# A change to a kernel

A Trainium2 kernel in Tile. Each change is traced through the code before it is run; then its result is given, and at the end why.

## The inputs

From the reference program:

~~~python
D_MODEL = 1024
BATCH = 1
SEQ = 512
DEPTH = 2
CONV_CH = 512
N_HEADS = 8
HEAD_DIM = 64
ATTN_CH = N_HEADS * HEAD_DIM
D_MIX = CONV_CH + ATTN_CH
D_IN = 2 * CONV_CH + 3 * ATTN_CH
CONV_K = 31
GRID_W = 64
WIN_R = 8
WIN_C = 16
Q_CB = 16
N_CB = GRID_W // Q_CB
BAND_C = Q_CB + WIN_C
D_FF = 2816
N_EXPERTS = 8
TOP_K = 2
D_FF_EXPERT = 3584
MOE_BLK = 128
N_DENSE = (DEPTH + 1) // 2
N_MOE = DEPTH // 2
D_PLE = 256
LN_EPS = 1e-5
DEEPNORM_ALPHA = (2.0 * DEPTH) ** 0.25
DEEPNORM_BETA = (8.0 * DEPTH) ** -0.25
kernel_name = "hybrid_conformer_natten_moe_deepnorm_encoder"
_drawn_inputs = setup_inputs
def setup_inputs(seed: int = 0) -> dict:
    key = jax.random.key(seed)
    ks = jax.random.split(key, 32)
    f32 = jnp.float32
    nrm = lambda k, shape, s: jax.random.normal(k, shape, f32) * s
    gain = lambda k, shape: 1.0 + 0.02 * jax.random.normal(k, shape, f32)
    return {
        "x": jax.random.normal(ks[0], (BATCH, SEQ, D_MODEL), f32),
        "p": jax.random.normal(ks[1], (DEPTH, BATCH, SEQ, D_PLE), f32),
        "ln_in_g": gain(ks[2], (D_MODEL,)),
        "ln_in_b": nrm(ks[3], (D_MODEL,), 0.02),
        "w_in": nrm(ks[4], (DEPTH, D_MODEL, D_IN), D_MODEL ** -0.5),
        "b_in": nrm(ks[5], (DEPTH, D_IN), 0.02),
        "conv_w": nrm(ks[6], (DEPTH, CONV_K, CONV_CH), CONV_K ** -0.5),
        "conv_b": nrm(ks[7], (DEPTH, CONV_CH), 0.02),
        "conv_ln_g": gain(ks[8], (DEPTH, CONV_CH)),
        "conv_ln_b": nrm(ks[9], (DEPTH, CONV_CH), 0.02),
        "rpb": nrm(ks[10], (DEPTH, N_HEADS, 2 * WIN_R - 1, 2 * WIN_C - 1), 0.02),
        "w_out": nrm(ks[11], (DEPTH, D_MIX, D_MODEL), D_MIX ** -0.5 * DEEPNORM_BETA),
        "b_out": nrm(ks[12], (DEPTH, D_MODEL), 0.02),
        "ln1_g": gain(ks[13], (DEPTH, D_MODEL)),
        "ln1_b": nrm(ks[14], (DEPTH, D_MODEL), 0.02),
        "ffn_w1": nrm(ks[15], (N_DENSE, D_MODEL, D_FF), D_MODEL ** -0.5),
        "ffn_w3": nrm(ks[16], (N_DENSE, D_MODEL, D_FF), D_MODEL ** -0.5),
        "ffn_w2": nrm(ks[17], (N_DENSE, D_FF, D_MODEL), D_FF ** -0.5 * DEEPNORM_BETA),
        "w_router": nrm(ks[18], (N_MOE, D_MODEL, N_EXPERTS), D_MODEL ** -0.5),
        "moe_w1": nrm(ks[19], (N_MOE, N_EXPERTS, D_MODEL, D_FF_EXPERT), D_MODEL ** -0.5),
        "moe_w3": nrm(ks[20], (N_MOE, N_EXPERTS, D_MODEL, D_FF_EXPERT), D_MODEL ** -0.5),
        "moe_w2": nrm(ks[21], (N_MOE, N_EXPERTS, D_FF_EXPERT, D_MODEL), D_FF_EXPERT ** -0.5 * DEEPNORM_BETA),
        "ple_w": nrm(ks[22], (DEPTH, D_PLE, D_MODEL), D_PLE ** -0.5 * DEEPNORM_BETA),
        "ple_gate_w": nrm(ks[23], (DEPTH, D_MODEL, D_MODEL), D_MODEL ** -0.5),
        "ple_gate_b": nrm(ks[24], (DEPTH, D_MODEL), 0.02),
        "ln2_g": gain(ks[25], (DEPTH, D_MODEL)),
        "ln2_b": nrm(ks[26], (DEPTH, D_MODEL), 0.02),
    }
def setup_inputs(seed=0):
    import zlib
    import numpy as np
    out = dict(_drawn_inputs(seed))
    spreads = {}
    factors = {'b_in': 6.306,
     'conv_b': 4.451,
     'conv_ln_g': 4.884,
     'conv_ln_b': 6.48,
     'rpb': 52.245,
     'ple_gate_b': 24.908,
     'b_out': 3.021}
    for name, (base, spread) in spreads.items():
        noise = np.random.default_rng([zlib.crc32(name.encode()), seed]).standard_normal(out[name].shape)
        drawn = base * np.exp(spread * noise) if base else spread * noise
        out[name] = __import__('jax').numpy.asarray(drawn.astype(out[name].dtype))
    for name, factor in factors.items():
        out[name] = (out[name] * factor).astype(out[name].dtype)
    return out
~~~

## The kernel

This version passes the check below. Parts that the changes do not touch are left out, as marked.

~~~python
from contextlib import ExitStack
import numpy as np
import concourse.bass as bass
import concourse.tile as tile
from concourse import mybir
from concourse._compat import with_exitstack
from concourse.masks import make_identity
F32 = mybir.dt.float32
F32R = mybir.dt.float32r
F16 = mybir.dt.float16
I32 = mybir.dt.int32
U32 = mybir.dt.uint32
AF = mybir.ActivationFunctionType
OP = mybir.AluOpType
AX = mybir.AxisListType
PSUM = bass.MemoryType.PSUM
DRAM = bass.MemoryType.DRAM
P = 128
T = 512
TB = T // P
D = 1024
KD = D // P
DEPTH = 2
CH = 512
CB = CH // P
NH = 8
KW = 31
GW = 64
ROWS = T // GW
QC = 16
BAND = 32
NCB = GW // QC
BAND0 = [min(max(j * QC - 8, 0), GW - BAND) for j in range(NCB)]
DFF = 2816
FB = DFF // P
DPLE = 256
NE = 8
FE = 3584
EPS = 1e-5
ALPHA = (2.0 * DEPTH) ** 0.25
NEG = -1.0e30
C_BIN, C_CW, C_CB, C_CG, C_CLB, C_L1G, C_L1B, C_L2G, C_L2B, C_N = 0, 20, 144, 148, 152, 156, 164, 172, 180, 188
RANKS = (0, 1, 2, 3, 7, 6, 5, 4)
LEVELS = (tuple(range(128, 513, 32)), (128, 160, 192, 256, 320, 384, 448, 512), (64, 128, 160, 192, 256, 352), (64, 128, 160, 192, 256),
          (64, 96, 128), (64, 96, 128, 160), (64, 96, 128, 160, 192), (64, 96, 128, 160, 192, 256))
NL = max(len(l) for l in LEVELS)
NB = max(len(l) for l in LEVELS[4:])
def _possible(p, a, b):
    low = LEVELS[p][a - 1] + 1 if a else 0
    low = max(low, LEVELS[4 + p][b - 1] + 1 if b else 0)
    if p == 0:
        low = max(low, 2 * T // NE)
    need = LEVELS[4 + p][b - 1] + 1 if b else 0
    return low <= LEVELS[p][a] and (p + 1) * low + (NE - 2 * p - 1) * need <= 2 * T and (p > 0 or low + (NE - 1) * LEVELS[p][a] >= 2 * T)
@with_exitstack
def encoder_kernel(ctx: ExitStack, tc: tile.TileContext, A: dict, out: bass.AP, dbg=None):
    nc = tc.nc
    dbg = dbg or {}
    stop = dbg.get("stop", "")
    const = ctx.enter_context(tc.tile_pool(name="const", bufs=1))
    small = ctx.enter_context(tc.tile_pool(name="small", bufs=4))
    res = ctx.enter_context(tc.tile_pool(name="res", bufs=1))
    wraw = ctx.enter_context(tc.tile_pool(name="wraw", bufs=3))
    mpool = ctx.enter_context(tc.tile_pool(name="mpool", bufs=2))
    psum = ctx.enter_context(tc.tile_pool(name="psum", bufs=6, space=PSUM))
    dram = ctx.enter_context(tc.tile_pool(name="dram", bufs=1, space=DRAM))
    def mm_tile(shape=None):
        return psum.tile(shape or [P, 512], F32, tag="mm", name="mm", bufs=6)
    def tp_tile(shape=None):
        return psum.tile(shape or [P, 4, P], F32, tag="tp", name="tp", bufs=2)
    R = [res.tile([P, D], F32, name=f"R{t}") for t in range(TB)]
    cols = const.tile([P, DEPTH * C_N + 16], F32, name="cols")
    nc.scalar.dma_start(cols, A["cols"])
    def load_x(tb):
        nc.sync.dma_start(R[tb], A["x"][0, tb * P:(tb + 1) * P, :])
    load_x(0)
    ident = const.tile([P, P], F32, name="ident")
    make_identity(nc, ident)
    onesm = const.tile([P, P], F32, name="onesm")
    nc.vector.memset(onesm, 1.0 / CH)
    neghalf = const.tile([P, 4], F32, name="neghalf")
    nc.gpsimd.memset(neghalf, -0.5)
    def col(i, base, k=0):
        c = i * C_N + base + k
        return cols[:, c:c + 1]
    def bcast_row(dst, row):
        n = row.shape[-1]
        nc.sync.dma_start(dst, bass.AP(tensor=row.tensor, offset=row.offset, ap=[[0, P], [1, n]]))
    def split(hi, lo, src, eng=None):
        nc.scalar.activation(hi, src, AF.Copy)
        (eng or nc.vector).tensor_tensor(lo, src, hi.bitcast(F32), op=OP.subtract)
    def mm3(o, lh, ll, rh, rl, start, stop):
        nc.tensor.matmul(o, lhsT=lh, rhs=rh, start=start, stop=False)
        nc.tensor.matmul(o, lhsT=lh, rhs=rl, start=False, stop=False)
        nc.tensor.matmul(o, lhsT=ll, rhs=rh, start=False, stop=stop)
    dense = ExitStack()
    whl = dense.enter_context(tc.tile_pool(name="whl", bufs=3))
    tpool = dense.enter_context(tc.tile_pool(name="tpool", bufs=2))
    def hunit():
        return tpool.tile([P, 2, 4, T], F32R, tag="T", name="T")
    def unit():
        return mpool.tile([P, 2, 4, T], F32R, tag="M", name="M")
    def kslice(w, r0, nk, c0, n):
        return w[r0:r0 + nk * P, c0:c0 + n].rearrange("(k p) c -> p k c", p=P)
    class Stream:
        def __init__(self):
            self.specs, self.ready = [], []
        def add(self, a, b, *pieces):
            self.specs.append((a, b, pieces))
        def issue(self, eng=None, hi_eng=None):
            if not self.specs:
                return
            hi, lo = whl.tile([P, 2048], F32R, tag="hi", name="hi"), whl.tile([P, 2048], F32R, tag="lo", name="lo")
            w, low = self.load(self.specs.pop(0), hi, lo, hi_eng)
            self.ready.append(w)
            if eng is False:
                return low
            low(eng)
        def load(self, spec, hi, lo, hi_eng=None):
            a, b, pieces = spec
            raw = wraw.tile([P, 2048], F32, tag="raw", name="raw")[:, :a * b].rearrange("p (a b) -> p a b", b=b)
# ... lines 122 to 127 left out
            else:
                hi_eng.tensor_copy(hi, raw)
            def low(eng=None, part=slice(None)):
                (eng or nc.vector).tensor_tensor(lo[:, part], raw[:, part], hi[:, part].bitcast(F32), op=OP.subtract)
            return (hi, lo), low
        def next(self):
            return self.ready.pop(0)
    st = Stream()
    FG = ((0, 8), (8, 8), (16, 6))
# ... lines 137 to 156 left out
    class LayerNorm:
        def __init__(self, work, gcol, bcol, hT, bufs=3, full=2):
            self.work, self.gcol, self.bcol, self.hT, self.xn, self.st, self.bufs, self.full = work, gcol, bcol, hT, {}, {}, bufs, full
        def stats(self, tb):
            x = R[tb]
            s6 = small.tile([P, 2, 6], F32, name="s6")
            for h in range(2):
                nc.vector.bn_stats(s6[:, h], x[:, h * 512:(h + 1) * 512])
            mv = small.tile([P, 2], F32, name="mv")
            nc.vector.bn_aggr(mv, s6)
            ve = small.tile([P, 1], F32, name="ve")
            nc.vector.tensor_scalar(ve, mv[:, 1:2], EPS, None, op0=OP.add)
            rs = small.tile([P, 1], F32, name="rs")
            nc.gpsimd.tensor_tensor(rs, ve, neghalf[:, :1], op=OP.pow)
            nm = small.tile([P, 1], F32, name="nmr")
            nc.gpsimd.tensor_scalar(nm, mv[:, 0:1], -1.0, rs, op0=OP.mult, op1=OP.mult)
            self.st[tb] = rs, nm
        def apply(self, tb):
            rs, nm = self.st.pop(tb)
            xn = self.work.tile([P, D], F32, name="xn", tag="w4k", bufs=self.bufs)
            nc.scalar.activation(xn, R[tb], AF.Identity, scale=rs, bias=nm)
            self.xn[tb] = xn
        def rows(self, g, b, extra=None):
            self.rg = self.work.tile([P, D], F32, name="rg", tag="rg", bufs=1)
            self.rb = self.work.tile([P, D], F32, name="rb", tag="rb", bufs=1)
            bcast_row(self.rg, g)
            bcast_row(self.rb, b)
            if extra is not None:
                bo = self.work.tile([P, D], F32, name="bo", tag="bo", bufs=1)
                bcast_row(bo, extra)
                nc.gpsimd.tensor_scalar(self.rg, self.rg, ALPHA, 0.0, op0=OP.mult, op1=OP.add)
                nc.gpsimd.tensor_scalar(self.rb, self.rb, ALPHA, 0.0, op0=OP.mult, op1=OP.add)
                nc.gpsimd.tensor_tensor(self.rb, self.rb, bo, op=OP.add)
        def update(self, tb):
            nc.gpsimd.tensor_tensor(R[tb], self.xn[tb], self.rg, op=OP.mult)
            nc.gpsimd.tensor_tensor(R[tb], R[tb], self.rb, op=OP.add)
        def turn(self, tb, nxt=None):
# ... lines 194 to 201 left out
            for h in range(2):
                full = self.work.tile([P, 4, P], F32, name="full", tag="w2k", bufs=self.full)
# ... lines 204 to 212 left out
    def tok_block(ps, tb, un, k0, nk, w, start, stop):
        uh, ul = un[:, 0], un[:, 1]
        ts = slice(tb * P, (tb + 1) * P)
        for k in range(nk):
            mm3(ps, uh[:, k0 + k, ts], ul[:, k0 + k, ts], w[0][:, k], w[1][:, k], start and k == 0, stop and k == nk - 1)
    def pair_chunks():
        a, b = st.next(), st.next()
        return a, b
    def half_blocks(hT, done, before={}, eng=None):
        pss = [mm_tile() for _ in range(TB)]
        for h in range(2):
# ... lines 224 to 233 left out
    def value_blocks(hT, w, within, after):
        pss = []
        for tb in range(TB):
            ps = mm_tile()
            for h in range(2):
                tok_block(ps, tb, hT[h], 0, 4, w[h], h == 0, h == 1)
                (after if h else within).get(tb, lambda: None)()
            pss.append(ps)
        return pss
    def proj_phase(i, hT, vps):
        with ExitStack() as es:
            ap = es.enter_context(tc.tile_pool(name=f"attn{i}", bufs=1))
            vd = dram.tile([T, CH], F32, name=f"vd{i}")
            vb = ap.tile([P, CH], F32, name="vb", tag="u", bufs=3)
            bcast_row(vb, A["b_in"][i, 2048:2560])
            for tb in range(TB):
                vt = ap.tile([P, CH], F32, name="vt", tag="w2k", bufs=4)
                nc.vector.tensor_tensor(vt, vps[tb], vb, op=OP.add)
                nc.sync.dma_start(vd[tb * P:(tb + 1) * P, :], vt)
            hbias = ap.tile([P, 8], F32, name="hbias")
            nc.vector.tensor_scalar(hbias, cols[:, i * C_N:i * C_N + 8], 0.5, None, op0=OP.mult)
            acc = [ap.tile([P, T], F32, name=f"acc{c}") for c in range(CB)]
            acc2 = ap.tile([P, T], F32, name="part3")
# ... lines 257 to 261 left out
            def load_v(hp):
                v = ap.tile([P, NCB, 2, P], F32, name="v", bufs=2)
                for j in range(NCB):
                    for ih in range(2):
                        src = vd[:, :].rearrange("(r c) n -> r c n", c=GW)[ih * 4:ih * 4 + 4, BAND0[j]:BAND0[j] + BAND, hp * P:(hp + 1) * P]
                        nc.sync.dma_start(v[:, j, ih], src)
                vb_hp[hp] = v
            class Tile:
                pass
            def load_bias(t):
                t.E = ap.tile([P, 2, 256], F32, name="E", bufs=2)
                nc.sync.dma_start(t.E, A["bias"][i, t.hp, t.j])
            def stage_a(t):
# ... lines 275 to 277 left out
                t.S = ap.tile([P, 2, 256], F32, name="S", bufs=3)
                mx = small.tile([P, 2], F32, name="mx")
                sm = small.tile([P, 2], F32, name="sm")
# ... lines 281 to 287 left out
                nm = small.tile([P, 2], F32, name="nm")
# ... lines 289 to 292 left out
            def stage_b(t):
                pt = tp_tile()
                for s in range(2):
                    for ih in range(2):
                        nc.tensor.transpose(pt[:, 2 * s + ih], t.S[:, s, ih * P:(ih + 1) * P], ident)
                t.pT = ap.tile([P, 4, P], F32, name="pT", bufs=2)
                nc.scalar.activation(t.pT, pt, AF.Copy)
                t.rc = small.tile([P, 2], F32, name="rc")
                nc.vector.reciprocal(t.rc, t.sm)
            def stage_c(t):
                po = mm_tile([P, 2, 64])
                for s in range(2):
                    for ih in range(2):
                        nc.tensor.matmul(po[:, s], lhsT=t.pT[:, 2 * s + ih], rhs=vb_hp[t.hp][:, t.j, ih, s * 64:(s + 1) * 64],
                                         start=ih == 0, stop=ih == 1)
                t.o = ap.tile([P, 2, 64], F32, name="o", bufs=2)
                nc.vector.tensor_tensor(t.o, po, t.rc[:, :, None].to_broadcast([P, 2, 64]), op=OP.mult)
            def stage_d(t):
                pt = tp_tile([P, P])
                nc.tensor.transpose(pt, t.o.rearrange("p a b -> p (a b)"), ident)
                pv = pt.rearrange("p (r c) -> p r c", c=QC)
                mh = ma_h[:, t.hp].rearrange("p (r c) -> p r c", c=GW)[:, :, t.j * QC:(t.j + 1) * QC]
                ml = ma_l[:, t.hp].rearrange("p (r c) -> p r c", c=GW)[:, :, t.j * QC:(t.j + 1) * QC]
                nc.scalar.activation(mh, pv, AF.Copy)
                nc.vector.tensor_tensor(ml, pv, mh.bitcast(F32), op=OP.subtract)
            def slot(main=None, light=False):
                for t in list(pipe):
                    t.age += 1
# ... lines 321 to 335 left out
                if ready:
# ... lines 337 to 340 left out
                    if ready:
                        load_bias(ready[0])
            def hblock(w, c0, evac):
                o = mm_tile()
                def half(h):
                    def f():
                        th, tl = hT[h][:, 0], hT[h][:, 1]
                        for q in range(4):
                            k = 4 * h + q
                            mm3(o, w[0][:, k, c0:c0 + P], w[1][:, k, c0:c0 + P], th[:, q], tl[:, q], k == 0, k == KD - 1)
                        if h:
                            evac(o)
                    return f
                for h in range(2):
                    slot(half(h), light=c0 == 0)
            def glu(cb):
                w = st.next()
                st.issue(nc.gpsimd)
                at = ap.tile([P, T], F32, name="at", tag="w2k", bufs=4)
                tg = ap.tile([P, T], F32, name="tg", tag="w2k", bufs=4)
                u = ap.tile([P, T + 30], F32, name="u", tag="u", bufs=3)
# ... lines 362 to 369 left out
                def tap_v(t):
                    nc.vector.scalar_tensor_tensor(out=y, in0=u[:, t:t + T], scalar=cw(t), in1=y, op0=OP.mult, op1=OP.add)
                def tap_p(t, y):
                    tm = ap.tile([P, T], F32, name="tm", tag="w2k", bufs=4)
                    nc.scalar.activation(tm, u[:, t:t + T], AF.Copy, scale=cw(t))
                    nc.gpsimd.tensor_tensor(y, y, tm, op=OP.add)
# ... lines 376 to 382 left out
            def qkproj(hp):
# ... lines 384 to 386 left out
                q = ap.tile([P, T], F32, name="q", bufs=1)
                k = ap.tile([P, T], F32, name="k", bufs=1)
# ... lines 389 to 404 left out
            def part(ch, tbs, hps):
                def f():
                    for tb in tbs:
                        if pso[ch][tb] is None:
                            pso[ch][tb] = mm_tile()
                        ts = slice(tb * P, (tb + 1) * P)
                        for hp in hps:
                            mm3(pso[ch][tb], ma_h[:, hp, ts], ma_l[:, hp, ts], wo[ch][0][:, hp], wo[ch][1][:, hp], hp == 0, False)
                return f
# ... lines 414 to 427 left out
            for cb in range(CB):
                nc.vector.tensor_tensor(acc[cb], acc[cb], pm, op=OP.subtract)
                sq = ap.tile([P, T], F32, name="sq", tag="w2k", bufs=4)
# ... lines 431 to 438 left out
            ve = small.tile([P, 4], F32, name="ve4")
            nc.vector.tensor_scalar(ve, pvr, EPS, None, op0=OP.add)
            rs = small.tile([P, 4], F32, name="rs4")
# ... lines 442 to 462 left out
            def attn_block(tb):
                part(1, (tb,), range(4))()
            def conv_block(tb):
                tok_block(pso[1][tb], tb, mixc, 0, 4, wc, False, True)
                add_res(1, tb, pso[1][tb])
        return attn_block, conv_block
    def add_res(ch, tb, ps):
        x = R[tb][:, ch * 512:(ch + 1) * 512]
        nc.vector.tensor_tensor(x, x, ps, op=OP.add)
    class Ple:
        def __init__(self, work, i, hT, bufs):
            self.work, self.i, self.hT = work, i, hT
            pr = work.tile([P, TB, DPLE], F32, name="pr", tag="w4k", bufs=bufs)
            nc.sync.dma_start(pr, A["p"][i, 0].rearrange("(t p) c -> p t c", p=P))
            self.u = work.tile([P, 2, 4, T], F32R, name="U", tag="U", bufs=1)
            self.pT, self.wp = self.u[:, :, 0:2], self.u[:, :, 2:4]
            for k in range(2):
                pt = tp_tile()
                for tb in range(TB):
                    nc.tensor.transpose(pt[:, tb], pr[:, tb, k * P:(k + 1) * P], ident)
                v = pt.rearrange("p a b -> p (a b)")
                nc.scalar.activation(self.pT[:, 0, k], v, AF.Copy)
                nc.vector.tensor_tensor(self.pT[:, 1, k], v, self.pT[:, 0, k].bitcast(F32), op=OP.subtract)
            self.gb = work.tile([P, D], F32, name="gb", tag="bo", bufs=1)
            bcast_row(self.gb, A["ple_gate_b"][i])
        def half(self, ch):
            raw = wraw.tile([P, 2048], F32, tag="raw", name="raw")[:, :1024].rearrange("p (a b) -> p a b", b=512)
            nc.sync.dma_start(raw, kslice(A["ple_w"][self.i], 0, 2, ch * 512, 512))
            split(self.wp[:, 0], self.wp[:, 1], raw)
        def emb(self, tb):
            ts = slice(tb * P, (tb + 1) * P)
            pp = mm_tile()
            for k in range(2):
                mm3(pp, self.pT[:, 0, k, ts], self.pT[:, 1, k, ts], self.wp[:, 0, k], self.wp[:, 1, k], k == 0, k == 1)
            self.pp[tb] = pp
        def done(self, ch):
            cs = slice(ch * 512, (ch + 1) * 512)
            self.pp = {}
            def f(tb, ps):
                if tb not in self.pp:
                    self.emb(tb)
                z = self.work.tile([P, 512], F32, name="z", tag="w2k", bufs=2)
                nc.vector.tensor_tensor(z, ps, self.gb[:, cs], op=OP.add)
                nc.scalar.activation(z, z, AF.Sigmoid)
                nc.vector.tensor_tensor(z, z, self.pp[tb], op=OP.mult)
                nc.vector.scalar_tensor_tensor(out=R[tb][:, cs], in0=R[tb][:, cs], scalar=ALPHA, in1=z, op0=OP.mult, op1=OP.add)
            return f
    def ffn(work, hT):
        for g, (f0, nf) in enumerate(FG):
            gs = [unit() for _ in range((nf + 3) // 4)]
            for f in range(f0, f0 + nf):
# ... lines 514 to 525 left out
                s1 = work.tile([P, T], F32, name="s1", tag="w2k", bufs=2)
# ... lines 527 to 530 left out
            for ch in range(2):
                if f0 == 16 and ch == 1:
                    break
                if f0 == 16:
                    u = work.tile([P, 2, 4, T], F32R, name="U", tag="U", bufs=1)
# ... lines 536 to 548 left out
        def block(tb):
            ps = mm_tile()
            tok_block(ps, tb, gs[0], 0, 4, w[0], True, False)
            tok_block(ps, tb, gs[1], 0, 2, w[1], False, True)
            add_res(1, tb, ps)
        return block, first
    def dump():
        for tb in range(TB):
            nc.sync.dma_start(out[tb * P:(tb + 1) * P, :], R[tb])
    slot = const.tile([P, TB, NE], F32, name="slot")
    gates = const.tile([P, TB, NE, 2], F16, name="gates")
    dest = const.tile([P, TB, 2], I32, name="dest")
    arm = const.tile([P, NE], I32, name="arm")
    first = const.tile([P, NE], I32, name="first")
    order = const.tile([P, NE], I32, name="order")
    ydram = dram.tile([4 * T, D], F32, name="ydram")
    WS, XS, GS = 1024.0, 16.0, 1024.0
    class Route:
        def __init__(self, rt):
            self.rt = rt
            self.iota8 = self.tile("iota8", NE)
            nc.gpsimd.iota(self.iota8, pattern=[[1, NE]], base=0, channel_multiplier=0, allow_small_or_imprecise_dtypes=True)
            self.before, self.ones = self.tile("before", P), self.tile("ones", P)
            nc.gpsimd.memset(self.before, 1.0)
            nc.gpsimd.affine_select(out=self.before, in_=self.before, pattern=[[1, P]], compare_op=OP.is_gt, fill=0.0, base=0, channel_multiplier=-1)
            nc.gpsimd.memset(self.ones, 1.0)
            self.wr = self.tile("wr", KD, NE)
            nc.sync.dma_start(self.wr.rearrange("p k e -> p (k e)"), A["router"])
            self.levels = self.tile("levels", 2 * NE * NL + NE)
            nc.sync.dma_start(self.levels, A["levels"])
        def tile(self, name, *shape):
            return self.rt.tile([P, *shape], F32, name=name)
        def choice(self, hT):
# ... lines 582 to 588 left out
            ls, v8, f8 = self.tile("ls", TB, NE), self.tile("v8", TB, 8), self.tile("f8", TB, 8)
            i8 = self.rt.tile([P, TB, 8], U32, name="i8")
# ... lines 591 to 595 left out
            self.oh = oh = self.tile("oh", TB, 2, NE)
            wide = [P, TB, 2, NE]
            nc.vector.tensor_tensor(oh, self.iota8[:, None, None, :].to_broadcast(wide), f8[:, :, :2, None].to_broadcast(wide), op=OP.is_equal)
            self.sel = self.tile("sel", TB, NE)
            nc.vector.tensor_tensor(self.sel, oh[:, :, 0], oh[:, :, 1], op=OP.add)
            ed, es = self.tile("ed", TB, 2), self.tile("es", TB, 1)
# ... lines 602 to 604 left out
        def places(self):
# ... lines 606 to 611 left out
            pos = self.tile("pos", TB + 1, NE)
            nc.vector.tensor_copy(pos, pp)
            cnt, pos = pos[:, TB], pos[:, :TB]
            key, oh8, rank = self.tile("key", NE), self.tile("oh8", NE, NE), self.tile("rank", NE)
# ... lines 616 to 620 left out
            pm = self.tile("pm", TB, NE, NE)
            def permute(dst, src, back=False):
                nc.vector.tensor_tensor(pm[:, 0], oh8.rearrange("p r e -> p e r") if back else oh8, across(src), op=OP.mult)
                nc.vector.tensor_reduce(dst, pm[:, 0], axis=AX.X, op=OP.add)
            def permute4(dst, src):
                wide = [P, TB, NE, NE]
                nc.vector.tensor_tensor(pm, oh8[:, None].to_broadcast(wide), src[:, :, None, :].to_broadcast(wide), op=OP.mult)
                nc.vector.tensor_reduce(dst, pm, axis=AX.X, op=OP.add)
            cr, orf = self.tile("cr", NE), self.tile("orf", NE)
# ... lines 630 to 632 left out
            gt, af, pad = self.tile("gt", NE, NL), self.tile("af", NE), self.tile("pad", NE)
            th, wd = (self.levels[:, q * NE * NL:(q + 1) * NE * NL].rearrange("p (e l) -> p e l", l=NL) for q in range(2))
            nc.vector.tensor_tensor(gt, cr[:, :, None].to_broadcast([P, NE, NL]), th, op=OP.is_gt)
            nc.vector.tensor_reduce(af, gt, axis=AX.X, op=OP.add)
            nc.vector.scalar_tensor_tensor(out=af[:, :4], in0=af[:, :4], scalar=float(NB), in1=af[:, 4:], op0=OP.mult, op1=OP.add)
            nc.vector.tensor_scalar(af[:, :4], af[:, :4], -float(NB + 1), None, op0=OP.add)
            nc.vector.tensor_copy(arm, af)
            sl = self.tile("sl", TB, NE)
            nc.vector.scalar_tensor_tensor(out=sl, in0=pos, scalar=1.0, in1=self.sel, op0=OP.add, op1=OP.mult)
            permute4(slot, sl)
            nc.vector.tensor_scalar(slot, slot, -1.0, None, op0=OP.add)
            er, g2 = self.tile("er", TB, 1), self.tile("g2", TB, 2, NE)
            nc.vector.tensor_reduce(self.es[:, :, 0], self.ed, axis=AX.X, op=OP.add)
            nc.vector.reciprocal(er, self.es)
            nc.vector.scalar_tensor_tensor(out=self.ed, in0=self.ed, scalar=GS, in1=er.to_broadcast([P, TB, 2]), op0=OP.mult, op1=OP.mult)
            nc.vector.tensor_tensor(g2, self.oh, self.ed[:, :, :, None].to_broadcast([P, TB, 2, NE]), op=OP.mult)
            nc.vector.tensor_tensor(sl, g2[:, :, 0], g2[:, :, 1], op=OP.add)
            gp = self.tile("gp", TB, NE)
# ... lines 651 to 655 left out
            start, base, df = self.tile("start", NE), self.tile("base", NE), self.tile("df", TB, 2)
# ... lines 657 to 665 left out
    def state16(un, tb):
        h16 = un.rearrange("p a b c -> p (a b c)").bitcast(F16).rearrange("p (s t d) -> p s t d", s=2, t=TB)
        hi, lo = h16[:, 0, tb], h16[:, 1, tb]
        nc.scalar.activation(hi, R[tb], AF.Copy, scale=XS)
        nc.vector.scalar_tensor_tensor(out=lo, in0=R[tb], scalar=XS, in1=hi, op0=OP.mult, op1=OP.subtract)
        return h16
    def moe(mo, h16):
        nf = FE // P
        iota = mo.tile([P, T], F16, name="iota")
        nc.gpsimd.iota(iota, pattern=[[1, T]], base=0, channel_multiplier=0, allow_small_or_imprecise_dtypes=True)
        more = unit().rearrange("p a b c -> p a (b c)").bitcast(F32)
        SP, POOL = mybir.EngineType.SP, mybir.EngineType.Pool
        class Expert:
            def __init__(self, r, n):
                self.r, self.n = r, n
            def specs(self):
                e = bass.ds(exps[self.r], 1)
                for f in range(nf):
                    yield KD, A["w13"][e, f]
                for d in range(4):
                    for q in range(4):
                        yield 7, A["w2"][e, 4 * d + q]
            def slots(self, S):
                n, self.S = self.n, S
                for tb in range(TB):
                    nc.vector.tensor_scalar(self.S[:, tb], iota[:, :n], slot[:, tb, self.r:self.r + 1], None, op0=OP.is_equal)
            def gather(self, X):
                n, S, self.X = self.n, self.S, X
                g = min(KD, 1 << ((512 // n).bit_length() - 1))
                for s in range(2):
                    for k0 in range(0, KD, g):
                        px = mm_tile([P, g, n])
                        for k in range(g):
                            for tb in range(TB):
                                nc.tensor.matmul(px[:, k], lhsT=h16[:, s, tb, (k0 + k) * P:(k0 + k + 1) * P], rhs=S[:, tb],
                                                 start=tb == 0, stop=tb == TB - 1)
                        if s == 0:
                            nc.scalar.activation(X[:, s, k0:k0 + g], px, AF.Copy)
                        else:
                            nc.vector.tensor_copy(X[:, s, k0:k0 + g], px)
            def weights(self):
                n = self.n
                self.gc = mo.tile([P, 4], F32, name="gc", bufs=4)
                pg = tp_tile([P, 4, 2])
                cuts = [(b, min(P, n - b)) for b in range(0, n, P)]
                for b, m in cuts:
                    for tb in range(TB):
                        nc.tensor.matmul(pg[:m, b // P], lhsT=self.S[:, tb, b:b + m], rhs=gates[:, tb, self.r], start=tb == 0, stop=tb == TB - 1)
                for b, m in cuts:
                    nc.vector.tensor_reduce(self.gc[:m, b // P:b // P + 1], pg[:m, b // P], axis=AX.X, op=OP.add)
            def mmf(self, o, w, k, c, x, start, stop):
                cs = slice(c * P, (c + 1) * P)
                nc.tensor.matmul(o, lhsT=w[0][:, k, cs], rhs=x[0], start=start, stop=False)
                nc.tensor.matmul(o, lhsT=w[0][:, k, cs], rhs=x[1], start=False, stop=False)
                nc.tensor.matmul(o, lhsT=w[1][:, k, cs], rhs=x[0], start=False, stop=stop)
            def step(self, j, w):
                n, X, G = self.n, self.X, self.G
                if j < nf:
                    ps = [mm_tile([P, n]) for _ in range(2)]
                    for c in range(2):
                        for k in range(KD):
                            self.mmf(ps[c], w, k, c, (X[:, 0, k], X[:, 1, k]), k == 0, k == KD - 1)
                    sil = mo.tile([P, T], F32, name="sil", bufs=2)[:, :n]
                    def gated():
                        nc.scalar.activation(sil, ps[0], AF.Silu, scale=1.0 / (WS * XS))
                        nc.vector.scalar_tensor_tensor(out=sil, in0=ps[1], scalar=1.0 / WS, in1=sil, op0=OP.mult, op1=OP.mult)
                    def after():
                        nc.scalar.activation(G[:, 0, j], sil, AF.Copy)
                        nc.gpsimd.tensor_tensor(G[:, 1, j], sil, G[:, 0, j], op=OP.subtract)
                    return [gated, after]
                d, q = divmod(j - nf, 4)
                if q == 0:
                    self.ps = [mm_tile([P, n]) for _ in range(2)]
                ps = self.ps
                for c in range(2):
                    for k in range(7):
                        f = 7 * q + k
                        self.mmf(ps[c], w, k, c, (G[:, 0, f], G[:, 1, f]), f == 0, f == nf - 1)
                if q < 3:
                    return []
                yT = []
                def after():
                    for c in range(2):
                        y = mo.tile([P, T], F32, name="yT", bufs=4)[:, :n]
                        nc.scalar.activation(y, ps[c], AF.Copy, scale=1.0 / (WS * XS * GS))
                        yT.append(y)
                def rows(b):
                    m = min(P, n - b)
                    pt = tp_tile([P, 256])
                    for c in range(2):
                        nc.tensor.transpose(pt[:m, c * P:(c + 1) * P], yT[c][:, b:b + m], ident)
                    Y = mo.tile([P, 256], F32, name="Y", bufs=4)
                    nc.vector.tensor_scalar(Y[:m], pt[:m], self.gc[:m, b // P:b // P + 1], None, op0=OP.mult)
                    eng, row = (nc.sync, rows_sp) if self.r % 4 == 3 and d == 3 else (nc.gpsimd, rowv)
                    eng.dma_start(ydram[bass.ds(row[self.r] + b, m), d * 256:(d + 1) * 256], Y[:m])
                return [after] + [lambda b=b: rows(b) for b in range(0, n, P)]
        def group(*xs):
            if not xs:
                return
            nt = sum(x.n for x in xs)
            todo, js = [], [list(x.specs()) for x in xs]
            for j in range(len(js[0])):
                for x, sp in zip(xs, js):
                    todo.append((x, j) + sp[j])
            ready, count = [], [0]
            def issue():
                if not todo:
                    return
                x, j, a, src = todo.pop(0)
                m = count[0] % 5
                count[0] += 1
                raw = (wraw.tile([P, 2048], F32, tag="raw", name="raw") if m < 3 else more[:, m - 3])[:, :a * 256]
                nc.sync.dma_start(raw, src.rearrange("e p n -> p (e n)"))
                hi = mo.tile([P, 2048], F16, name="whi", bufs=3)[:, :a * 256]
                lo = mo.tile([P, 2048], F16, name="wlo", bufs=3)[:, :a * 256]
                nc.scalar.activation(hi, raw, AF.Copy, scale=WS)
                nc.vector.scalar_tensor_tensor(out=lo, in0=raw, scalar=WS, in1=hi, op0=OP.mult, op1=OP.subtract)
                ready.append((x, j, [v.rearrange("p (a b) -> p a b", b=256) for v in (hi, lo)]))
            S = mo.tile([P, TB, nt], F16, name="S")
            b = 0
            for x in xs:
                x.slots(S[:, :, b:b + x.n])
                b += x.n
            issue()
            X = mo.tile([P, 2, KD, nt], F16, name="X")
            G = mo.tile([P, 2, nf, nt], F16, name="G")
            b = 0
            for x in xs:
                x.G = G[:, :, :, b:b + x.n]
                x.gather(X[:, :, :, b:b + x.n])
                b += x.n
            issue()
            for x in xs:
                x.weights()
            late = []
            while ready:
                issue()
                x, j, w = ready.pop(0)
                now = x.step(j, w)
                if late:
                    late.pop(0)()
                if now:
                    now.pop(0)()
                late += now
            for f in late:
                f()
        exps = [nc.values_load(order[0:1, r:r + 1], engines=[SP], min_val=0, max_val=NE - 1) for r in range(NE)]
        rowv = [nc.values_load(first[0:1, r:r + 1], engines=[POOL], min_val=0, max_val=3 * T) for r in range(NE)]
        rows_sp = {r: nc.values_load(first[0:1, r:r + 1], engines=[SP], min_val=0, max_val=3 * T) for r in (3, 7)}
        for p in range(4):
            v = nc.values_load(arm[0:1, p:p + 1], min_val=0, max_val=len(LEVELS[p]) * NB - 1)
            for i, _ in enumerate(tc.Switch(v, len(LEVELS[p]) * NB)):
                a, b = divmod(i, NB)
                if b < len(LEVELS[4 + p]) and _possible(p, a, b) and ("only" not in dbg or (p, a, b) in dbg["only"]):
                    group(Expert(p, LEVELS[p][a]), Expert(4 + p, LEVELS[4 + p][b]))
    def finish(work):
        gb = wraw.tile([P, 2048], F32, tag="raw", name="raw")
        gr, br = gb[:, :D], gb[:, D:]
        bcast_row(gr, A["ln2_g"][1])
        bcast_row(br, A["ln2_b"][1])
        for t2 in range(0, TB, 2):
            for s in range(2):
                for tb in (t2, t2 + 1):
                    nc.gpsimd.indirect_dma_start(out=R[tb], out_offset=None, in_=ydram[:, :],
                                                 in_offset=bass.IndirectOffsetOnAxis(ap=dest[:, tb, s:s + 1], axis=0), compute_op=OP.add)
        ln = LayerNorm(work, None, None, None, bufs=4)
        for tb in range(TB + 1):
            if tb < TB:
                ln.stats(tb)
                ln.apply(tb)
                if tb == 2:
                    nc.gpsimd.tensor_tensor(ln.xn[1], ln.xn[1], gr, op=OP.mult)
            if tb:
                x = ln.xn[tb - 1]
                if tb != 2:
                    nc.vector.tensor_tensor(x, x, gr, op=OP.mult)
                nc.vector.tensor_tensor(x, x, br, op=OP.add)
                nc.sync.dma_start(out[(tb - 1) * P:tb * P, :], x)
    dense.enter_context(tc.manual_schedule())
    hT = [hunit(), hunit()]
    with tc.tile_pool(name="ln0", bufs=1) as work:
# ... lines 847 to 850 left out
        low = st.issue(False, hi_eng=nc.vector)
# ... lines 852 to 859 left out
        def third():
            ln.stats(3)
            ln.turn(2, 3)
            ln.rows(A["ln_in_g"], A["ln_in_b"], A["b_out"][0])
        def rest():
            st.issue()
            for tb in range(TB):
                ln.update(tb)
        def second():
            ln.turn(1)
            ln.stats(2)
            ln.apply(2)
        vps = value_blocks(hT, pair_chunks(), {0: second, 1: third, 2: lambda: ln.turn(3)}, {2: rest, 3: st.issue})
    for i in range(DEPTH):
        moe_layer = i % 2 == 1
        attn_block, conv_block = proj_phase(i, hT, vps)
        with tc.tile_pool(name=f"mid{i}", bufs=1) as work:
# ... lines 877 to 902 left out
            def third():
                ln.turn(TB - 1)
                ple.emb(1)
            def placed(tb, ps):
                if moe_layer:
                    h16[0] = state16(h16[1], tb)
                done(tb, ps)
                if moe_layer and tb == 0:
                    rt.choice(hT)
                if moe_layer and tb == 2:
                    rt.places()
# ... lines 914 to 917 left out
            if i == 0:
                zero = work.tile([P, D], F32, name="xn", tag="w4k", bufs=4)
# ... lines 920 to 934 left out
                def rest():
                    ln.turn(TB - 1)
                    for tb in range(TB):
                        ln.update(tb)
                    st.issue()
# ... lines 940 to 948 left out
    with tc.manual_schedule():
        with tc.tile_pool(name="moe", bufs=1) as mo:
            moe(mo, h16[0])
        with tc.tile_pool(name="fin", bufs=1) as work:
            finish(work)
def _cols(x, n):
    return np.ascontiguousarray(x.reshape(n, P).T)
def _host(inputs):
# ... lines 957 to 969 left out
    a = {"cols": np.ascontiguousarray(np.concatenate(parts, axis=1)),
         "levels": np.tile(np.concatenate([levels.ravel(), np.array(RANKS, np.float32)]), (P, 1))}
# ... lines 972 to 998 left out
_RAW = ["x", "p", "ln_in_g", "ln_in_b", "w_in", "b_in", "w_out", "b_out", "ln1_g", "ln1_b", "ffn_w1", "ffn_w3", "ffn_w2",
        "ple_w", "ple_gate_w", "ple_gate_b", "ln2_g", "ln2_b"]
def kernel(**inputs):
# ... lines 1002 to 1006 left out
    aps = {n: nc.dram_tensor(f"in_{n}_dram", a.shape, mybir.dt.from_np(a.dtype), kind="ExternalInput").ap()
           for n, a in host.items()}
    o = nc.dram_tensor("out_0_dram", (1, T, D), F32, kind="ExternalOutput").ap()
# ... lines 1010 to 1014 left out
~~~

## The check

Each version is built for the chip and then run in the instruction-level simulator with its race detector on. The run must end, and the outputs must be finite and agree with the reference within bounds. A version can fail by a data race, a semaphore race, a deadlock, NaN or inf, wrong values, a read of memory that it has not written, or a refusal by the build. The simulator fills memory that was never written with NaN and refuses most reads of bytes that still belong to an earlier tile. Tile gives a tile its slot at its first write; tiles of one tag take their slots in the order in which the code first writes them, while other ready work may be reordered; a deadlock over slots is found when the kernel is built.

## Change 1, to the kernel above

~~~diff
--- before.py
+++ after.py
@@ -40,18 +40,23 @@
 ALPHA = (2.0 * DEPTH) ** 0.25
 NEG = -1.0e30
 C_BIN, C_CW, C_CB, C_CG, C_CLB, C_L1G, C_L1B, C_L2G, C_L2B, C_N = 0, 20, 144, 148, 152, 156, 164, 172, 180, 188
-RANKS = (0, 1, 2, 3, 7, 6, 5, 4)
-LEVELS = (tuple(range(128, 513, 32)), (128, 160, 192, 256, 320, 384, 448, 512), (64, 128, 160, 192, 256, 352), (64, 128, 160, 192, 256),
-          (64, 96, 128), (64, 96, 128, 160), (64, 96, 128, 160, 192), (64, 96, 128, 160, 192, 256))
+RANKS = (0, 1, 2, 7, 6, 5, 4, 3)
+LEVELS = ((128, 160, 192, 224, 256, 288, 320, 352, 384, 416, 448, 480, 512), (128, 160, 176, 192, 224, 256, 320, 384, 448, 512),
+          (64, 96, 128, 144, 160, 176, 192, 256, 352), (64, 96, 128), (64, 96, 128, 160), (64, 108, 136, 176), (64, 96, 128, 160, 208), (64, 96, 128, 160, 192, 256))
+NCH = 44
+UNITS = ((0, 3, 0, 15), (0, 4, 15, 28), (0, 5, 28, 44), (1, 6, 0, 44), (2, 7, 0, 44))
 NL = max(len(l) for l in LEVELS)
-NB = max(len(l) for l in LEVELS[4:])
-def _possible(p, a, b):
-    low = LEVELS[p][a - 1] + 1 if a else 0
-    low = max(low, LEVELS[4 + p][b - 1] + 1 if b else 0)
-    if p == 0:
-        low = max(low, 2 * T // NE)
-    need = LEVELS[4 + p][b - 1] + 1 if b else 0
-    return low <= LEVELS[p][a] and (p + 1) * low + (NE - 2 * p - 1) * need <= 2 * T and (p > 0 or low + (NE - 1) * LEVELS[p][a] >= 2 * T)
+NB = max(len(l) for l in LEVELS[3:])
+def _possible(u, a, b):
+    i, j = UNITS[u][:2]
+    la, lb = LEVELS[i], LEVELS[j]
+    i, j = RANKS[i], RANKS[j]
+    low_j = lb[b - 1] + 1 if b else 0
+    low_i = max(low_j, la[a - 1] + 1 if a else 0)
+    most = i * T + (j - i) * la[a] + (NE - j) * min(la[a], lb[b])
+    return low_i <= la[a] and (i + 1) * low_i + (j - i) * low_j <= 2 * T <= most
+NT = max(LEVELS[u[0]][a] + LEVELS[u[1]][b] for n, u in enumerate(UNITS) for a in range(len(LEVELS[u[0]])) for b in range(len(LEVELS[u[1]]))
+         if _possible(n, a, b))
 @with_exitstack
 def encoder_kernel(ctx: ExitStack, tc: tile.TileContext, A: dict, out: bass.AP, dbg=None):
     nc = tc.nc
@@ -634,8 +639,10 @@
             th, wd = (self.levels[:, q * NE * NL:(q + 1) * NE * NL].rearrange("p (e l) -> p e l", l=NL) for q in range(2))
             nc.vector.tensor_tensor(gt, cr[:, :, None].to_broadcast([P, NE, NL]), th, op=OP.is_gt)
             nc.vector.tensor_reduce(af, gt, axis=AX.X, op=OP.add)
-            nc.vector.scalar_tensor_tensor(out=af[:, :4], in0=af[:, :4], scalar=float(NB), in1=af[:, 4:], op0=OP.mult, op1=OP.add)
-            nc.vector.tensor_scalar(af[:, :4], af[:, :4], -float(NB + 1), None, op0=OP.add)
+            for u0, nu, i, ni in ((3, 3, 0, 1), (6, 2, 1, 2)):
+                nc.vector.scalar_tensor_tensor(out=af[:, u0:u0 + nu], in0=af[:, i:i + ni].to_broadcast([P, nu]), scalar=float(NB), in1=af[:, u0:u0 + nu],
+                                               op0=OP.mult, op1=OP.add)
+            nc.vector.tensor_scalar(af[:, 3:], af[:, 3:], -float(NB + 1), None, op0=OP.add)
             nc.vector.tensor_copy(arm, af)
             sl = self.tile("sl", TB, NE)
             nc.vector.scalar_tensor_tensor(out=sl, in0=pos, scalar=1.0, in1=self.sel, op0=OP.add, op1=OP.mult)
@@ -676,21 +683,17 @@
         more = unit().rearrange("p a b c -> p a (b c)").bitcast(F32)
         SP, POOL = mybir.EngineType.SP, mybir.EngineType.Pool
         class Expert:
-            def __init__(self, r, n):
+            def __init__(self, r, n, b, S):
                 self.r, self.n = r, n
+                self.S = S[:, :, :n]
+                self.X = X_all[:, 2 * KD * b:2 * KD * (b + n)].rearrange("p (s k n) -> p s k n", s=2, n=n)
+                self.G = G_all[:, 2 * nf * b:2 * nf * (b + n)].rearrange("p (s k n) -> p s k n", s=2, n=n)
+                self.gc = gcs[:, r]
             def specs(self):
                 e = bass.ds(exps[self.r], 1)
-                for f in range(nf):
-                    yield KD, A["w13"][e, f]
-                for d in range(4):
-                    for q in range(4):
-                        yield 7, A["w2"][e, 4 * d + q]
-            def slots(self, S):
-                n, self.S = self.n, S
-                for tb in range(TB):
-                    nc.vector.tensor_scalar(self.S[:, tb], iota[:, :n], slot[:, tb, self.r:self.r + 1], None, op0=OP.is_equal)
-            def gather(self, X):
-                n, S, self.X = self.n, self.S, X
+                return [(KD, A["w13"][e, f]) for f in range(nf)] + [(7, A["w2"][e, c]) for c in range(NCH - nf)]
+            def gather(self):
+                n, S, X = self.n, self.S, self.X
                 g = min(KD, 1 << ((512 // n).bit_length() - 1))
                 for s in range(2):
                     for k0 in range(0, KD, g):
@@ -705,7 +708,6 @@
                             nc.vector.tensor_copy(X[:, s, k0:k0 + g], px)
             def weights(self):
                 n = self.n
-                self.gc = mo.tile([P, 4], F32, name="gc", bufs=4)
                 pg = tp_tile([P, 4, 2])
                 cuts = [(b, min(P, n - b)) for b in range(0, n, P)]
                 for b, m in cuts:
@@ -746,7 +748,7 @@
                 yT = []
                 def after():
                     for c in range(2):
-                        y = mo.tile([P, T], F32, name="yT", bufs=4)[:, :n]
+                        y = mo.tile([P, T], F32, name="yT", bufs=3)[:, :n]
                         nc.scalar.activation(y, ps[c], AF.Copy, scale=1.0 / (WS * XS * GS))
                         yT.append(y)
                 def rows(b):
@@ -754,26 +756,33 @@
                     pt = tp_tile([P, 256])
                     for c in range(2):
                         nc.tensor.transpose(pt[:m, c * P:(c + 1) * P], yT[c][:, b:b + m], ident)
-                    Y = mo.tile([P, 256], F32, name="Y", bufs=4)
+                    Y = mo.tile([P, 256], F32, name="Y", bufs=3)
                     nc.vector.tensor_scalar(Y[:m], pt[:m], self.gc[:m, b // P:b // P + 1], None, op0=OP.mult)
-                    eng, row = (nc.sync, rows_sp) if self.r % 4 == 3 and d == 3 else (nc.gpsimd, rowv)
+                    eng, row = (nc.sync, rows_sp) if self.r in rows_sp and d == 3 else (nc.gpsimd, rowv)
                     eng.dma_start(ydram[bass.ds(row[self.r] + b, m), d * 256:(d + 1) * 256], Y[:m])
                 return [after] + [lambda b=b: rows(b) for b in range(0, n, P)]
-        def group(*xs):
-            if not xs:
-                return
-            nt = sum(x.n for x in xs)
-            todo, js = [], [list(x.specs()) for x in xs]
-            for j in range(len(js[0])):
-                for x, sp in zip(xs, js):
-                    todo.append((x, j) + sp[j])
+        def unit_of(xi, xj, c0, c1):
+            mine, other = range(c0, c1), list(range(NCH))
+            todo = []
+            for m, c in enumerate(mine):
+                if c1 - c0 == NCH:
+                    n = 1
+                else:
+                    n = NCH * m // (c1 - c0 - 1) - (NCH * (m - 1) // (c1 - c0 - 1) if m else 0)
+                    todo += [(xj, other.pop(0)) for _ in range(n)]
+                todo.append((xi, c))
+                if c1 - c0 == NCH:
+                    todo.append((xj, other.pop(0)))
+            specs = {x: x.specs() for x in (xi, xj)}
+            todo = [(x, c) + specs[x][c] for x, c in todo]
+            new = [xj] if c0 else [xi, xj]
             ready, count = [], [0]
             def issue():
                 if not todo:
                     return
                 x, j, a, src = todo.pop(0)
-                m = count[0] % 5
-                count[0] += 1
+                m = turn[0] % 5
+                turn[0] += 1
                 raw = (wraw.tile([P, 2048], F32, tag="raw", name="raw") if m < 3 else more[:, m - 3])[:, :a * 256]
                 nc.sync.dma_start(raw, src.rearrange("e p n -> p (e n)"))
                 hi = mo.tile([P, 2048], F16, name="whi", bufs=3)[:, :a * 256]
@@ -781,27 +790,20 @@
                 nc.scalar.activation(hi, raw, AF.Copy, scale=WS)
                 nc.vector.scalar_tensor_tensor(out=lo, in0=raw, scalar=WS, in1=hi, op0=OP.mult, op1=OP.subtract)
                 ready.append((x, j, [v.rearrange("p (a b) -> p a b", b=256) for v in (hi, lo)]))
-            S = mo.tile([P, TB, nt], F16, name="S")
-            b = 0
-            for x in xs:
-                x.slots(S[:, :, b:b + x.n])
-                b += x.n
             issue()
-            X = mo.tile([P, 2, KD, nt], F16, name="X")
-            G = mo.tile([P, 2, nf, nt], F16, name="G")
-            b = 0
-            for x in xs:
-                x.G = G[:, :, :, b:b + x.n]
-                x.gather(X[:, :, :, b:b + x.n])
-                b += x.n
+            if len(new) == 2:
+                xi.gather()
             issue()
-            for x in xs:
-                x.weights()
             late = []
             while ready:
                 issue()
                 x, j, w = ready.pop(0)
+                if x is xj and j == 0:
+                    x.gather()
                 now = x.step(j, w)
+                if x in new:
+                    x.weights()
+                    new.remove(x)
                 if late:
                     late.pop(0)()
                 if now:
@@ -809,15 +811,26 @@
                 late += now
             for f in late:
                 f()
+        turn = [0]
         exps = [nc.values_load(order[0:1, r:r + 1], engines=[SP], min_val=0, max_val=NE - 1) for r in range(NE)]
         rowv = [nc.values_load(first[0:1, r:r + 1], engines=[POOL], min_val=0, max_val=3 * T) for r in range(NE)]
-        rows_sp = {r: nc.values_load(first[0:1, r:r + 1], engines=[SP], min_val=0, max_val=3 * T) for r in (3, 7)}
-        for p in range(4):
-            v = nc.values_load(arm[0:1, p:p + 1], min_val=0, max_val=len(LEVELS[p]) * NB - 1)
-            for i, _ in enumerate(tc.Switch(v, len(LEVELS[p]) * NB)):
-                a, b = divmod(i, NB)
-                if b < len(LEVELS[4 + p]) and _possible(p, a, b) and ("only" not in dbg or (p, a, b) in dbg["only"]):
-                    group(Expert(p, LEVELS[p][a]), Expert(4 + p, LEVELS[4 + p][b]))
+        rows_sp = {r: nc.values_load(first[0:1, r:r + 1], engines=[SP], min_val=0, max_val=3 * T) for r in UNITS[-1][:2]}
+        X_all = mo.tile([P, 2 * KD * NT], F16, name="X")
+        G_all = mo.tile([P, 2 * nf * NT], F16, name="G")
+        gcs = mo.tile([P, NE, 4], F32, name="gcs")
+        for u, (i, j, c0, c1) in enumerate(UNITS):
+            li, lj = LEVELS[i], LEVELS[j]
+            S = mo.tile([P, TB, max(LEVELS[q][-1] + LEVELS[r][-1] for q, r, *_ in UNITS)], F16, name="S", bufs=1)
+            for r, b, n in ((i, 0, li[-1]), (j, li[-1], lj[-1]))[1 if c0 else 0:]:
+                for tb in range(TB):
+                    nc.vector.tensor_scalar(S[:, tb, b:b + n], iota[:, :n], slot[:, tb, r:r + 1], None, op0=OP.is_equal)
+            v = nc.values_load(arm[0:1, 3 + u:4 + u], min_val=0, max_val=len(li) * NB - 1)
+            start = turn[0]
+            for k, _ in enumerate(tc.Switch(v, len(li) * NB)):
+                a, b = divmod(k, NB)
+                if b < len(lj) and _possible(u, a, b) and ("only" not in dbg or (u, a, b) in dbg["only"]):
+                    turn[0] = start
+                    unit_of(Expert(i, li[a], 0, S), Expert(j, lj[b], li[a], S[:, :, li[-1]:]), c0, c1)
     def finish(work):
         gb = wraw.tile([P, 2048], F32, tag="raw", name="raw")
         gr, br = gb[:, :D], gb[:, D:]
~~~

### Trace

1. The hunks, in order.
   - Constants: `RANKS`, `LEVELS`, `NCH`, `UNITS`, `NB`, `_possible` and `NT`.
   - `places`: `af` combines columns 3 to 7 with heavy columns 0 to 2.
   - `Expert`: takes `S`, `X`, `G` and `gc` as views of shared tiles.
   - `specs` returns a list, `slots` goes, and `weights` no longer allocates `gc`.
   - `yT` and `Y` go from 4 to 3 buffers, and the SP store goes by `rows_sp`.
   - `unit_of` replaces `group`: rank 0 is spread over three units, and xj's gather and the weights move into the loop.
   - The tail allocates `X_all`, `G_all`, `gcs` and one `S` per unit, and keeps `turn`.

2. Arm index. The lengths of `LEVELS` are 13, 10, 9, 3, 4, 4, 5, 6, so `NL` stays 13 and `NB` stays 6. The loop `(3, 3, 0, 1), (6, 2, 1, 2)` gives columns 3, 4, 5 as `af[0]*6+af[j]`, and columns 6, 7 from `af[1]`, `af[2]`. Inputs 0 to 2 are never overwritten. After subtracting 7 this is 6a+b, which `divmod(k, NB)` undoes. `arm[0:1, 3 + u:4 + u]` reaches column 7, inside [P, NE]. The threshold rows come from `_host`, partly left out, but `levels` and `RANKS` are its visible ingredients.

3. Can a real count fall into an empty arm? `_possible` bounds the sum of sorted counts by (i+1)·low_i+(j−i)·low_j below, and by i·512+(j−i)·la+(8−j)·min(la,lb) above. Both are valid bounds, so no occurring pair is dropped. The top levels 128, 160, 176, 208, 256 and 352 cover 1024/8, /7, /6, /5, /4 and /3.

4. Space. `NT` candidates: unit 0 gives 512+96=608; unit 1 gives 512+96=608; unit 2 gives 512+108=620 (481+5·65=806); unit 3 gives 512+64=576; unit 4 gives 352+256=608. `NT` is 620. X and G take 144 bytes per column: 89280, against 87552 for the former maximum of 608. S takes 4·720·2=5760, against 4864. `yT` gives back 2048 and `Y` 1024. The net is +1728+896−3072=−448 bytes, and `gcs` (128 bytes) replaces four small tiles. Space does not grow.

5. Is rank 0's state preserved? In units 0, 1, 2 it sits at `b=0` with width `li[a]`; `a` comes from the same `af[0]`, so the views coincide. X is gathered in unit 0 (`if len(new) == 2`). G chunks 0..14 are written in unit 0 and 15..27 in unit 1, and unit 2 starts at 28, the first w2 chunk. Each unit ends with `for f in late: f()`, so the last G write is emitted before the next unit reads. Column `gcs[:, 0]` is written in unit 0 and read in unit 2.

6. S in units 1 and 2 leaves columns 0..511 unwritten. Does anything read them? `new = [xj] if c0` withholds both `gather` and `weights` from xi, and xj uses `S[:, :, li[-1]:]`, written by the loop for `(j, li[-1], lj[-1])`. The widest slice ends at 512+208=720, the allocated width.

7. New widths. For 108, `g` is 4, and 4·108·4=1728 bytes fit a 2 KiB bank; 136, 144, 176 and 208 give `g` 2. Their last cuts are m=8, 16, 48 and 80. The groups in `pg` and `px` run to completion one after another, so the Trainium skill's warning in PSUM — Partial Sum Buffer about two groups open in one bank and quadrant does not apply. Reads use `[:m]` only.

8. First trips. Unit 0, m=0: n=0, so xi chunk 0 comes first, after its gather. m=1: three xj chunks; `if x is xj and j == 0` gathers before `step`, and `weights` follows. The last trip, m=14, reaches 44·14//14=44. Unit 2's m=15 also reaches 44, so every xj chunk runs. Both issues before the loop keep `ready` two ahead. Raw slots go by `turn`, reset to `start` per arm, with equal lengths in every arm.

9. `yT` with 3 buffers. In unit 3 at n=512, xi chunk 31 takes two and leaves four row closures; xj chunk 31 then runs one, and its second `yT` needs a slot that closures 1 to 3 still read. Is that a cycle? Strictly in code order the fourth closure would come after a matmul whose weight cast follows the blocked ScalarE copy, which would deadlock. The stated rule fixes only first-write order within a tag; the transposes need only the older `yT` and `tp` slots, and the cast only its own tag, so all are ready work that may go ahead.

10. `sil` with 2 buffers in unit 2. After xi chunk 31 at n=512, `late` is r0..r3. Then xj 8 leaves r1,r2,r3,a8; xj 9 leaves r2,r3,a8,a9; xj 10 runs r2 and then `gated`, wanting a third `sil` while a8 is still queued. Code order on ScalarE would block itself here, as at n≥288. Under the same rule a8 is ready once its `gated` finished, depends on no new `sil`, and may be placed first. The build of every arm depends on this, and `manual_schedule()` is where it could be lost.

11. PSUM: unit 2 holds xi's two `mm` tiles over four chunks, and each xj up step takes two more, within 6, from a free pool. `rows_sp` is (2, 7), the last unit, and its `d == 3` stores use loaded SP registers. `ydram` rows: for example 512+512+6·64=1408 padded rows fit 2048. The start lines are left out.

12. Weighing. Indices, shared regions, shapes and space close on printed lines. The riskiest new accesses are the `sil` and `yT` reuse of steps 9 and 10; letting ready work pass closes both, and a strictly kept code order would instead give a slot deadlock at build. The forecast is a pass, with deadlock the main alternative.

Verdict before the run: it passes the check (chance of passing: 58 in 100).

### Result

The version deadlocked.

~~~text
DeadlockException: Deadlock detected!
Tile sil_310073 (needed by I-310080, InstActivation from kernel.py::732) is waiting for a slot of tag 'sil' (without tag= or offset=, a tile's tag is its name) of pool 'moe' (bufs=2); all of that tag's slots are held by sil_309943, sil_310008.
If the tiles on a line above must be live at the same time, raise bufs= for their tag or give some of them another tag.
  line 1023, in kernel: with tile.TileContext(nc) as tc:
~~~

## Trying a fix

Step 10 already found this: `sil_309943` and `sil_310008` hold both `sil` slots for queued `after` closures, and `I-310080` in `gated` wants a third. `manual_schedule()` keeps code order. Step 9's `yT` block is the same slip. This repair emits the releasing closures before the new tile.

~~~diff
--- before.py
+++ after.py
@@ -807,7 +807,9 @@
                 if late:
                     late.pop(0)()
+                while late and now and j >= nf:
+                    late.pop(0)()
                 if now:
                     now.pop(0)()
-                late += now
+                late = now + late if j < nf else late + now
             for f in late:
                 f()
~~~

An up chunk's `after` now stands first and runs on the next trip, so at most one `sil` is held when `gated` takes another. Every queued row closure runs before a down chunk writes `yT`, so three buffers suffice. G's last column is still written before the down chunk that reads it. No tile grows. What remains is risk that the deadlock hid: the shared views across units and the left-out lines. Chance of passing: 76 in 100.

The patched version passed the check.

The run confirms that the two edits together end the deadlock, in the check only, since the patched version was not run on a chip. This cures the fault and keeps the change's units, widths and buffer counts. It changes the order of emission: queued row closures now wait behind each up chunk's `after` and can run in a bunch before a down chunk's `yT` copies. Neither the drain nor the `yT` deadlock it guards against was tested alone, so neither is proven.

## Why change 1 failed

The deciding rule is that under `with tc.manual_schedule():`, which encloses `moe`, a closure emitted later did not overtake the blocked activation. The wait arises in unit 2, `(0, 5, 28, 44)`, where up chunks follow three or more row closures in the single `late` queue. Before the change both experts ran the same chunk index, so no up chunk stood behind row closures.

On a chip. The build stops while the instructions are being ordered, so no program exists and nothing reaches a chip.

The trace in hindsight. Step 10 found the exact queue and the n≥288 bound, then let it pass because a8 "may be placed first". The step itself named `manual_schedule()` as the place where that could be lost. Only unit 2 arms with a heavy level of 288 or more meet the `sil` wait, but one such arm is enough to stop the whole build.

Step 9 closes on the same unsound assumption. In code order, unit 3 at n=512 wants a fourth `yT` with three slots while closures 1 to 3 are queued. No run showed that wait, since the build stopped at `sil`; the patched version drains the queue before those copies. Step 12 is wrong for the same reason where it says that letting ready work pass closes both. The space, `_possible` and index counts of steps 2 to 8 recount correctly from the printed lines.

To carry over. When a change interleaves phases that share one queue of deferred closures under `manual_schedule`, run the queue by hand in code order: any closure that frees a slot must pop before the first write that needs that slot, wherever the closure runs on, or waits for work on, the engine that this write blocks.
